# A change to a kernel

A Trainium2 kernel in Tile. Each change is traced through the code before it is run; then its result is given, and at the end why.

## The inputs

From the reference program:

~~~python
D_MODEL = 1024
BATCH = 1
SEQ = 512
DEPTH = 2
CHUNK = 64
N_META = 16
N_HEADS_A = 8
HEAD_DIM = 64
D_A = N_HEADS_A * HEAD_DIM
N_IDX_HEADS = 8
IDX_DIM = HEAD_DIM
TOPK_MAX = 256
POOL_WINDOWS = (2, 4, 8, 16)
N_POOL_GROUPS = len(POOL_WINDOWS)
D_B = D_MODEL // 2
POOL_GROUP_DIM = D_B // N_POOL_GROUPS
Q_BLOCK = 128
ROPE_THETA = 10000.0
EPS = 1e-6
NEG_INF = -1e30
IN_WIDTHS = (D_A, HEAD_DIM, HEAD_DIM, D_A, D_B, D_B, N_IDX_HEADS * IDX_DIM, IDX_DIM, N_IDX_HEADS, 2 * D_MODEL)
D_IN = sum(IN_WIDTHS)
kernel_name = 'hybrid_dsa_pool_gated_block'
_drawn_inputs = setup_inputs
def setup_inputs(seed: int = 0) -> dict:
    key = jax.random.key(seed)
    ks = jax.random.split(key, 12)
    def nrm(k, shape, scale):
        return scale * jax.random.normal(k, shape, jnp.float32)
    return {
        'x': nrm(ks[0], (BATCH, SEQ, D_MODEL), 1.0),
        'meta_tokens': nrm(ks[1], (N_META, D_MODEL), 1.0),
        'norm_gain': 1.0 + nrm(ks[2], (DEPTH, D_MODEL), 0.05),
        'w_in': nrm(ks[3], (DEPTH, D_MODEL, D_IN), D_MODEL ** -0.5),
        'q_norm_gain': 1.0 + nrm(ks[4], (DEPTH, HEAD_DIM), 0.05),
        'k_norm_gain': 1.0 + nrm(ks[5], (DEPTH, HEAD_DIM), 0.05),
        'pool_w': nrm(ks[6], (DEPTH, N_POOL_GROUPS, POOL_GROUP_DIM, POOL_GROUP_DIM), POOL_GROUP_DIM ** -0.5),
        'pool_b': nrm(ks[7], (DEPTH, D_B), 0.02),
        'pool_scale': 1.0 + nrm(ks[8], (DEPTH, D_B), 0.1),
        'w_branch_a': nrm(ks[9], (DEPTH, D_A, D_MODEL), D_A ** -0.5),
        'w_branch_b': nrm(ks[10], (DEPTH, D_B, D_MODEL), D_B ** -0.5),
        'w_out': nrm(ks[11], (DEPTH, D_MODEL, D_MODEL), D_MODEL ** -0.5),
    }
def setup_inputs(seed=0):
    import zlib
    import numpy as np
    out = dict(_drawn_inputs(seed))
    spreads = {}
    factors = {'q_norm_gain': 8.0, 'k_norm_gain': 8.0, 'pool_b': 6.016}
    for name, (base, spread) in spreads.items():
        noise = np.random.default_rng([zlib.crc32(name.encode()), seed]).standard_normal(out[name].shape)
        drawn = base * np.exp(spread * noise) if base else spread * noise
        out[name] = jnp.asarray(drawn.astype(out[name].dtype))
    for name, factor in factors.items():
        out[name] = (out[name] * factor).astype(out[name].dtype)
    return out
~~~

## The kernel

This version passes the check below. Parts that the changes do not touch are left out, as marked.

~~~python
from collections import deque
from contextlib import ExitStack
import concourse.bass as bass
import concourse.tile as tile
from concourse import mybir
from concourse._compat import with_exitstack
F32 = mybir.dt.float32
F32R = mybir.dt.float32r
AF = mybir.ActivationFunctionType
OP = mybir.AluOpType
AX = mybir.AxisListType
def mark(label):
    pass
D = 1024
KT = D // 128
T = 528
NM = 16
NH = 8
HD = 64
EPS = 1e-6
BIG = 1e30
TAKEN = -3e38
IDX_SCALE = (NH ** -0.5) * (HD ** -0.5)
TOK = [(0, 16), (16, 128), (144, 128), (272, 128), (400, 128)]
# ... lines 25 to 45 stand in the diff
    def bank(tag, dt=F32):
        return psum.tile([128, 512], dt, tag=tag, name=tag, bufs=BANKS[tag])
    def w_rows(w, c0, cols):
        return w.rearrange("(k p) e -> p k e", p=128)[:, :, c0:c0 + cols]
    chunks = []
    for l in range(2):
        wi = w_rows(w_in[l], 0, w_in.shape[2])
        chunks.append([(wi[:, :, 512:640], 0), (wi[:, :, 2688:2816], 128)])
        order = [2176, 2432, 1664, 1920, 1408, 1152, 0, 640, 896, 256, 3784, 4040, 4296, 4552]
# ... lines 55 to 60 left out
    raws, ready = {}, {}
    def w_load():
# ... lines 63 to 66 left out
        kt = chunks[c][0][0].shape[1]
        cols = 2048 // kt
        raws[c] = []
        for s in range(2):
            r = wpool.tile([128, kt // 2, cols], F32, tag="raw", name="raw", bufs=3)
            for src, o in chunks[c]:
                nc.sync.dma_start(r[:, :, o:o + src.shape[2]], src[:, s * kt // 2:(s + 1) * kt // 2, :])
            raws[c].append(r)
    prep_q = deque()
    def w_prep_enqueue():
        c = W["prep"]
        if c >= len(chunks):
            return
        W["prep"] += 1
        kt = chunks[c][0][0].shape[1]
        cols = 2048 // kt
# ... lines 83 to 108 stand in the diff
    rate = [1]
    def later(fn, n=2):
        pend.append((count[0] + n, fn))
    def pump(n=1):
        for _ in range(n):
            while fill:
                try:
                    next(fill[0])
                    break
# ... lines 118 to 144 stand in the diff
    def drain():
        while fill:
            pump()
    warm = one.tile([128, 1], F32, name="warm")
    ones = one.tile([128, 1], F32, name="ones")
    dve.memset(ones, 1.0)
    act.activation(warm, ones, AF.Exp)
    consts = one.tile([128, NCOL], F32, name="consts")
    par = one.tile([32, 128], F32, name="par")
    gains = one.tile([128, 2, 2, 64], F32, name="gains")
    xt = one.tile([128, 4, D], F32, tag="C", name="xt")
# ... lines 156 to 172 left out
    ctab = consts[:, 328:648].rearrange("p (t d) -> p t d", t=5)
    stab = consts[:, 648:968].rearrange("p (t d) -> p t d", t=5)
    identr = one.tile([128, 128], F32R, name="identr")
    act.copy(identr, ident)
    mhalf = one.tile([128, 1], F32, name="mhalf")
    dve.memset(mhalf, -0.5)
    parT = one.tile([128, 32], F32, name="parT")
    psc = one.tile([128, 8], F32, name="psc")
    res = one.tile([128, KT, T], F32, name="res")
# ... lines 182 to 185 left out
    wab = one.tile([128, 4, NH], F32, name="wab")
    wsg = one.tile([128, 4, NH], F32, name="wsg")
    Cq = one.tile([128, 5, 64], F32, name="Cq")
    Sq = one.tile([128, 5, 64], F32, name="Sq")
# ... lines 190 to 192 left out
    def small(n, name):
        return tmp.tile([128, n], F32, tag=f"sm{n}", name=name, bufs=6)
    def tables(l):
        gk = tmp.tile([128, 64], F32, tag="gk", name="gk", bufs=1)
        gp.tensor_scalar(gk, gains[:, 1, l], -0.125, None, op0=OP.mult)
        gq = gains[:, 0, l]
        def bc(g):
            return g[:, None, :].to_broadcast([128, 5, 64])
        def sw(g):
            return g.rearrange("p (a d) -> p a d", a=2)[:, None, ::-1, :].to_broadcast([128, 5, 2, 32])
        s4 = stab.rearrange("p t (a d) -> p t a d", a=2)
        for tab, g, w in ((Ck, gk, Sk), (Cq, gq, Sq)):
            gp.tensor_tensor(tab, ctab, bc(g), op=OP.mult)
            gp.tensor_tensor(w.rearrange("p t (a d) -> p t a d", a=2), s4, sw(g), op=OP.mult)
    def inv_rms(o, i, n):
        gp.tensor_scalar(o, i, 1.0 / n, EPS, op0=OP.mult, op1=OP.add)
        gp.tensor_tensor(o, o, mhalf[:o.shape[0], :1].to_broadcast(list(o.shape)), op=OP.pow)
    HT = {}
    def norm_half(l, hf, rstd):
        a, n = (0, HB) if hf == 0 else (HB, T - HB)
        rb = bank("a")
        for t in ((0, 1, 2) if hf == 0 else (3, 4)):
            s, m = TOK[t]
            pe.transpose(rb[:, s - a:s - a + m], rstd[:m, t:t + 1].to_broadcast([m, 128]), ident[:m, :m])
# ... lines 217 to 228 stand in the diff
        o = s - hf * HB
        hi, lo = HT[hf]
        ps = bank("d")
        for k in range(KT):
            for j, (h, ww) in enumerate(((hi, w[0]), (hi, w[1]), (lo, w[0]))):
                pe.matmul(ps[:m, :256], h[:, k, o:o + m], ww[:, k, :], start=k == 0 and j == 0,
                          stop=k == KT - 1 and j == 2)
        return ps
    def dense(w, mt_, hf, o, n, rhs, kt=KT):
        ps = bank("d")
        hi, lo = rhs
        wh, wl = w
        for k in range(kt):
            lh, ll = wh[:, k, mt_ * 128:(mt_ + 1) * 128], wl[:, k, mt_ * 128:(mt_ + 1) * 128]
            for j, (a, b) in enumerate(((lh, hi), (lh, lo), (ll, hi))):
                pe.matmul(ps[:, :n], a, b[:, k, o:o + n], start=k == 0 and j == 0, stop=k == kt - 1 and j == 2)
        return ps
    def swapped(ap, h):
        return ap.rearrange("p (h a d) -> p h a d", h=h, a=2)[:, :, ::-1, :]
    def kv_post(l, t, ps):
        s, m = TOK[t]
        p2 = ps[:m, :256].rearrange("p (g c) -> p g c", g=2)[:, :, 0:64]
        sq = tmp.tile([128, 64], F32, tag="tt", name="sq", bufs=6)
        ss = small(1, "ss")
        act.activation(sq[:m], ps[:m, 0:64], AF.Square, accum_out=ss[:m])
        rk = small(1, "rk")
        inv_rms(rk[:m], ss[:m], HD)
        t1 = tmp.tile([128, HB], F32, tag="tt", name="t1", bufs=6)
        t2 = tmp.tile([128, HB], F32, tag="tt", name="t2", bufs=6)
        v1 = t1[:m, :128].rearrange("p (g d) -> p g d", g=2)
        for g, (C, S) in enumerate(((Ck, Sk), (ctab, stab))):
            dve.tensor_tensor(v1[:, g], p2[:, g], C[:m, t], op=OP.mult)
            dve.tensor_tensor(t2[:m, 64 * g:64 * g + 64].rearrange("p (a d) -> p a d", a=2),
                              p2[:, g].rearrange("p (a d) -> p a d", a=2)[:, ::-1, :],
                              S[:m, t].rearrange("p (a d) -> p a d", a=2), op=OP.mult)
        if t:
            act.activation(V[:, t - 1, :], ps[:, 64:128], AF.Copy, scale=0.5)
            act.activation(wab[:, t - 1], ps[:, 192:200], AF.Abs, scale=IDX_SCALE)
            act.activation(wsg[:, t - 1], ps[:, 192:200], AF.Sign)
        else:
            act.activation(VM, ps[:m, 64:128], AF.Copy, scale=0.5)
            def meta_values():
                rp = bank("a")
                pe.matmul(rp[:, :64], repl, VM, start=True, stop=True)
# ... lines 273 to 285 stand in the diff
                pe.transpose(tp[:, j * 128:j * 128 + m], ks[:m, j, :], identr[:m, :m])
# ... lines 287 to 299 stand in the diff
            ss = small(4, "ss4")
# ... lines 301 to 324 stand in the diff
        for hh in range(4):
            h = 4 * g + hh
            r = tmp.tile([128, 544], F32, tag="L", name="r", bufs=LB)
            for o, w in KPARTS[i]:
                ps = bank("a")
                pe.matmul(ps[:, :w], qS[:, hh, :], KI[0][:, 0, o:o + w], start=True, stop=False)
# ... lines 331 to 355 stand in the diff
            dve.tensor_scalar(SC[i], SC[i], TAKEN, BIG, op0=OP.not_equal, op1=OP.mult)
            if i == 0:
                dve.memset(SC[0][0:64, n - 64:n], BIG)
        yield
    QS = {}
    SIL = {}
    split_q = []
    def attention(ensure):
# ... lines 364 to 390 stand in the diff
                dve.tensor_scalar(pms[i][:, 2 * j + hh, :], L[hh][:, 0:16], rs[:, hh:hh + 1], None, op0=OP.mult)
            st[u] = L
        def turn(u):
            i = u // 4
            L = st[u]
            pts = []
            for b0 in range(1, i + 2, 2):
                bs = [b for b in (b0, b0 + 1) if b <= i + 1]
                tp = bank("a")
                for x_, b in enumerate(bs):
                    for p in range(2):
                        c = (2 * x_ + p) * 128
                        pe.transpose(tp[:, c:c + 128], L[p][:, TOK[b][0]:TOK[b][0] + 128], ident)
                pt = tmp.tile([128, 4, 128], F32, tag="P", name="pt", bufs=3)
                act.copy(pt[:, :2 * len(bs)], tp[:, :256 * len(bs)].rearrange("p (a c) -> p a c", c=128))
                pts.append((bs, pt))
            st[u] = pts
        def values(u):
            i, j = divmod(u, 4)
            if j == 0:
                pvs[i] = bank("v")
            for bs, pt in st.pop(u):
                for x_, b in enumerate(bs):
                    for p in range(2):
                        pe.matmul(pvs[i][64 * p:64 * p + 64, j * 128:(j + 1) * 128], V[:, b - 1, :],
                                  pt[:, 2 * x_ + p, :], start=j == 0 and b == 1, stop=False, skip_group_check=True)
        def meta_turn(i):
            tp = bank("a")
            pe.transpose(tp[:, :128], pms[i].rearrange("p h c -> p (h c)"), ident)
            pt = tmp.tile([128, 128], F32, tag="ptm", name="ptm", bufs=1)
            act.copy(pt, tp[:, :128])
            pms[i] = pt
        def meta_values(i):
# ... lines 424 to 441 stand in the diff
                    meta_turn(u // 4)
            yield
    def meta_attn(qm):
        ps = bank("a")
# ... lines 446 to 451 stand in the diff
        act.activation(lt[:, :16], ps[:, :16], AF.Exp, scale=-1.0, bias=mn, accum_out=sm)
        yield
        rs = small(1, "mrs")
        dve.reciprocal(rs, sm)
        dve.tensor_scalar(lt[:, :16], lt[:, :16], rs, None, op0=OP.mult)
        yield
# ... lines 458 to 468 stand in the diff
        yield
    ss0 = one.tile([128, 5], F32, name="ss0")
    rstd = one.tile([128, 5], F32, name="rstd0")
    dve.memset(ss0, 1.0)
    junk = one.tile([128, D], F32, tag="Ahi", name="junk")
    junk2 = one.tile([128, D], F32, tag="D", name="junk2")
    def x_half(hf):
        a, n = (0, HB) if hf == 0 else (HB, T - HB)
        ts_ = (0, 1, 2) if hf == 0 else (3, 4)
        for t in ts_:
            s, m = TOK[t]
            src = mt if t == 0 else xt[:, t - 1, :]
            if t:
                act.activation(junk[:m], src, AF.Square, accum_out=ss0[:m, t:t + 1])
            else:
                dve.scalar_tensor_tensor(junk2[:m], src, 1.0, src, op0=OP.mult, op1=OP.mult,
                                         accum_out=ss0[:m, t:t + 1])
        c = slice(0, 3) if hf == 0 else slice(3, 5)
        inv_rms(rstd[:, c], ss0[:, c], D)
        for k in range(KT):
            tp = bank("d" if k % 2 else "a")
            for t in ts_:
                s, m = TOK[t]
                src = mt if t == 0 else xt[:, t - 1, :]
                pe.transpose(tp[:, s - a:s - a + m], src[:, k * 128:(k + 1) * 128], ident[:m, :m])
            (act.copy if k % 2 else dve.tensor_copy)(res[:, k, a:a + n], tp[:, :n])
    mark("start")
    tp = bank("a")
    pe.transpose(tp[:, :32], par, ident[:32, :32])
    dve.tensor_copy(parT, tp[:, :32])
    dve.tensor_scalar(psc, parT[:, 24:32], 0.5, None, op0=OP.mult)
    w_prep_enqueue()
    x_half(0)
    flush_prep()
    norm_half(0, 0, rstd)
    def second_half():
        x_half(1)
        tables(0)
        norm_half(0, 1, rstd)
    hooks = {2: second_half}
    for l in range(2):
        full = [(0, 0, HB, 0), (1, HB, T - HB, 0)]
        halves = full if l == 0 else [(0, 16, HB - 16, 16), (1, HB, T - HB, 0)]
# ... lines 512 to 538 stand in the diff
            index_queries(t, 1, w)
            group_done()
        if l == 0:
            qm = one.tile([128, NH, 16], F32R, name="qm")
        def queries(g):
            mark(f"{l}q")
            w = chunk()
            for t in range(0 if l == 0 else 1, 5):
                if t == 0:
# ... lines 548 to 554 stand in the diff
        for c in range(2):
            w = chunk()
            for mi in range(2):
                j = 2 * c + mi
                for hf, a, n, o in halves:
# ... lines 560 to 587 stand in the diff
                j = 2 * c + mi
                u = tmp.tile([128, 544], F32, tag="L", name="u", bufs=LB)
                gp.memset(u[:, 0:16], 0.0)
                for hf, a, n, o in full:
# ... lines 592 to 610 stand in the diff
        SIL["a"] = sa
        for c in range(2):
            w = chunk()
            for mi in range(2):
                j = 2 * c + mi
                for hf, a, n, o in halves:
# ... lines 617 to 623 stand in the diff
            tables(1)
        mark(f"{l}mergeb")
        zb = one.tile([128, KT, T], F32, tag="C", name="zb")
        ta = {}
        def merge(w, j0, dst):
            for mi in range(2):
                j = j0 + mi
                if dst is None:
                    ta[j] = tmp.tile([128, T], F32, tag="B", name="ta", bufs=9)
                for hf, a, n, o in halves:
                    ps = dense(w, mi, hf, o, n, HT[hf])
                    act.activation(ta[j][:, a:a + n] if dst is None else dst[:, j, a:a + n], ps[:, :n], AF.Tanh,
                                   scale=0.5)
# ... lines 637 to 664 stand in the diff
        for c in range(2):
            w = chunk()
            for mi in range(4):
                j = 4 * c + mi
# ... lines 669 to 675 stand in the diff
        alo = one.tile([128, 4, T], F32R, tag="Alo", name="alo")
        def splits():
# ... lines 678 to 690 stand in the diff
            nn = HB if hf == 0 else T - HB
            Z[hf] = (one.tile([128, KT, nn], F32R, tag=f"h{hf}hi", name=f"z{hf}hi"),
                     one.tile([128, KT, nn], F32R, tag=f"h{hf}lo", name=f"z{hf}lo"))
        for c in range(2):
            w = chunk()
            for mi in range(4):
                j = 4 * c + mi
                for hf, a, n, o in halves:
                    ps = dense(w, mi, hf, a, n, (ahi, alo), kt=4)
                    d = ta[j][:, a:a + n]
                    dve.scalar_tensor_tensor(d, d, 1.0, ps[:, :n], op0=OP.add, op1=OP.mult)
                    dve.tensor_add(d, d, zb[:, j, a:a + n])
                    act.copy(Z[hf][0][:, j, o:o + n], d)
                    gp.tensor_sub(Z[hf][1][:, j, o:o + n], d, f(Z[hf][0][:, j, o:o + n]))
# ... lines 705 to 707 left out
        if l == 0:
            sq = tmp.tile([128, 544], F32, tag="L", name="sqs", bufs=LB)
# ... lines 710 to 712 left out
            def out_group(w, mi, j, halves):
                for hf, a, n, o in halves:
                    ps = dense(w, mi, hf, o, n, Z[hf])
                    d = res[:, j, a:a + n]
                    dve.scalar_tensor_tensor(d, ps[:, :n], 0.5, d, op0=OP.mult, op1=OP.add)
                    if j == 0:
                        act.activation(sq[:, a:a + n], d, AF.Square)
                    else:
                        t = tmp.tile([128, HB], F32, tag="tt", name="tq", bufs=6)
                        act.activation(t[:, :n], d, AF.Square)
                        gp.tensor_tensor(sq[:, a:a + n], sq[:, a:a + n], t[:, :n], op=OP.add)
# ... lines 724 to 727 left out
                    s, m = TOK[t]
                    pe.matmul(sp[:m, t:t + 1], sq[:, s:s + m], ones, start=True, stop=True)
                    dve.tensor_copy(mm[:m, t:t + 1], sp[:m, t:t + 1])
                c = slice(0, 3) if hf == 0 else slice(3, 5)
                inv_rms(rstd[:, c], mm[:, c], D)
            for c in range(2):
                w = chunk()
                for mi in range(2):
# ... lines 736 to 746 stand in the diff
            hooks = {1: lambda: stats(1), 2: lambda: norm_half(1, 1, rstd)}
        else:
            for c in range(4):
                w = chunk()
                for t in range(1, 5):
                    s, m = TOK[t]
                    hf = 0 if t <= 2 else 1
                    o = s - hf * HB
                    tp = bank("a")
                    for b in range(2):
                        pe.transpose(tp[:, b * 128:(b + 1) * 128], res[:, 2 * c + b, s:s + 128], ident)
                    rt = tmp.tile([128, HB], F32, tag="tt", name="rt", bufs=6)
                    act.copy(rt[:, :256], tp[:, :256])
                    hi, lo = Z[hf]
                    ps = bank("d")
                    for k in range(KT):
                        for jj, (h, ww) in enumerate(((hi, w[0]), (hi, w[1]), (lo, w[0]))):
                            pe.matmul(ps[:, :256], h[:, k, o:o + m], ww[:, k, :], start=k == 0 and jj == 0,
                                      stop=k == KT - 1 and jj == 2)
                    ot = tmp.tile([128, HB], F32, tag="tt", name="ot", bufs=6)
                    dve.scalar_tensor_tensor(ot[:, :256], ps[:, :256], 0.5, rt[:, :256], op0=OP.mult, op1=OP.add)
# ... lines 768 to 770 left out
_OUT = (1, 512, 1024)
# ... lines 772 to 776 left out
def _tables():
    import numpy as np
    inv = np.array(_INV_FREQ, np.uint32).view(np.float32)
    ang = (np.arange(T, dtype=np.float32)[:, None] * inv[None, :]).astype(np.float64)
# ... lines 781 to 794 left out
def kernel(**inputs):
    import numpy as np
    import concourse.bacc as bacc
    from concourse.bass_utils import run_bass_kernel_spmd
# ... lines 799 to 803 left out
    given += [("rows", np.concatenate(rows)), ("head_gains", np.concatenate(heads)), ("tables", _tables())]
    for name, a in given:
        arrays[f"in_{name}_dram"] = a
        args.append(nc.dram_tensor(f"in_{name}_dram", a.shape, mybir.dt.from_np(a.dtype), kind="ExternalInput").ap())
    args.append(nc.dram_tensor("out_0_dram", _OUT, F32, kind="ExternalOutput").ap())
# ... lines 809 to 812 left out
~~~

## The check

Each version is built for the chip and then run in the instruction-level simulator with its race detector on. The run must end, and the outputs must be finite and agree with the reference within bounds. A version can fail by a data race, a semaphore race, a deadlock, NaN or inf, wrong values, a read of memory that it has not written, or a refusal by the build. The simulator fills memory that was never written with NaN and refuses most reads of bytes that still belong to an earlier tile. Tile gives a tile its slot at its first write; tiles of one tag take their slots in the order in which the code first writes them, while other ready work may be reordered; a deadlock over slots is found when the kernel is built.

## Change 1, to the kernel above

~~~diff
--- before.py
+++ after.py
@@ -25,21 +25,46 @@
 HB = 272
 NCOL = 968
 LB = 6
-LAG = 2
-R_TOPK = 1.25
-S_TOPK = 2
-R_ATT = 1.05
+R_ATT = 1.15
+FULL = 0.95
 NK = [144, 272, 400, 528]
 KPARTS = [[(0, 272)], [(0, 272)], [(0, 400)], [(0, 272), (272, 256)]]
+class Metered:
+    def __init__(self, engine, cost):
+        self.engine, self.cost, self.us = engine, cost, 0.0
+    def __getattr__(self, name):
+        fn = getattr(self.engine, name)
+        def call(*a, **k):
+            self.us += self.cost(name, *a)
+            return fn(*a, **k)
+        return call
+def cols(ap):
+    n = 1
+    for d in ap.shape[1:]:
+        n *= d
+    return n
+def pe_cost(name, out, a, b):
+    if name == "transpose":
+        return 0.056 if a.dtype == F32R else 0.107
+    n = cols(b)
+    if a.dtype == F32R:
+        return (n if n >= 256 else 4 * n) / 2400
+    return 4 * n / 2400 / (2 if out.shape[0] <= 64 else 1)
+def dve_cost(name, out, a=None, *rest):
+    if name == "memset":
+        return 0.1
+    n = max(cols(out), cols(a))
+    return 0.1 + n * (0.00052 if name in ("tensor_copy", "tensor_scalar") else 0.00104)
 @with_exitstack
 def tile_block(ctx: ExitStack, tc: tile.TileContext, x, meta, w_in, pool_w, w_a, w_b, w_out, rows, hgain, c_tab, out):
     nc = tc.nc
-    pe, act, dve, gp = nc.tensor, nc.scalar, nc.vector, nc.gpsimd
+    act, gp = nc.scalar, nc.gpsimd
+    pe, dve = Metered(nc.tensor, pe_cost), Metered(nc.vector, dve_cost)
     one = ctx.enter_context(tc.tile_pool(name="one", bufs=1))
     wpool = ctx.enter_context(tc.tile_pool(name="wpool", bufs=2))
     tmp = ctx.enter_context(tc.tile_pool(name="tmp", bufs=2))
     psum = ctx.enter_context(tc.tile_pool(name="psum", bufs=4, space=bass.MemoryType.PSUM))
-    ctx.enter_context(tc.manual_schedule(engines={mybir.EngineType.PE}))
+    ctx.enter_context(tc.manual_schedule(engines={mybir.EngineType.PE, mybir.EngineType.DVE}))
     def f(ap):
         return ap.bitcast(F32)
     BANKS = {"d": 3, "a": 4, "v": 1}
@@ -83,26 +108,29 @@
         hi = wpool.tile([128, kt, cols], F32R, tag="whi", name="whi")
         lo = wpool.tile([128, kt, cols], F32R, tag="wlo", name="wlo")
         ready[c] = (hi, lo)
-        def step(s):
-            r = raws[c][s]
+        def high(s):
             a, b = s * kt // 2, (s + 1) * kt // 2
-            act.copy(hi[:, a:b], r)
-            dve.tensor_sub(lo[:, a:b], r, f(hi[:, a:b]))
+            act.copy(hi[:, a:b], raws[c][s])
+        def low(s):
+            a, b = s * kt // 2, (s + 1) * kt // 2
+            dve.tensor_sub(lo[:, a:b], raws[c][s], f(hi[:, a:b]))
             if s == 1:
                 del raws[c]
                 w_load()
-        prep_q.append(lambda: step(0))
-        prep_q.append(lambda: step(1))
+        def second():
+            low(0)
+            high(1)
+        prep_q.extend((lambda: high(0), second, lambda: low(1)))
     def flush_prep():
         while prep_q:
             prep_q.popleft()()
-    def chunk():
+    def chunk(ahead=True):
         flush_prep()
         c = W["use"]
         W["use"] += 1
-        w = ready.pop(c)
-        w_prep_enqueue()
-        return w
+        if ahead:
+            w_prep_enqueue()
+        return ready.pop(c)
     pend = deque()
     fill = deque()
     count = [0]
@@ -118,27 +146,32 @@
                 except StopIteration:
                     fill.popleft()
     credit = [0.0]
-    anchors = deque()
-    def last_dve():
-        for ins in reversed(nc.cur_bb.bb.instructions):
-            if ins.engine == mybir.EngineType.DVE:
-                return ins
+    sel = deque()
+    spare, seen = [0.0], [0.0, 0.0]
     def group_done():
         count[0] += 1
-        anchors.append(last_dve())
-        if len(anchors) > LAG + 1:
-            anchors.popleft()
-        if prep_q:
-            prep_q.popleft()()
         due = [p for p in pend if p[0] <= count[0]]
         for p in due:
             pend.remove(p)
         for p in due:
             p[1]()
+        if prep_q:
+            prep_q.popleft()()
         credit[0] += rate[0]
         n = int(credit[0])
         credit[0] -= n
         pump(n)
+        spare[0] += FULL * (pe.us - seen[0]) - (dve.us - seen[1])
+        spare[0] = min(spare[0], 3.0)
+        seen[0], seen[1] = pe.us, dve.us
+        while spare[0] > 0 and sel:
+            before = dve.us
+            try:
+                next(sel[0])
+            except StopIteration:
+                sel.popleft()
+            spare[0] -= dve.us - before
+        seen[1] = dve.us
     def flush():
         while pend:
             pend.popleft()[1]()
@@ -217,12 +250,16 @@
         hi = one.tile([128, KT, n], F32R, tag=f"h{hf}hi", name=f"h{hf}hi")
         lo = one.tile([128, KT, n], F32R, tag=f"h{hf}lo", name=f"h{hf}lo")
         HT[hf] = (hi, lo)
-        for k in range(KT):
-            t = tmp.tile([128, HB], F32, tag="tt", name="t", bufs=6)
-            dve.scalar_tensor_tensor(t[:, :n], res[:, k, a:a + n], parT[:, l * 8 + k:l * 8 + k + 1], rb[:, :n],
-                                     op0=OP.mult, op1=OP.mult)
-            act.copy(hi[:, k], t[:, :n])
-            (gp if k % 2 else dve).tensor_sub(lo[:, k], t[:, :n], f(hi[:, k]))
+        ts_ = {}
+        for k in range(KT + 1):
+            if k < KT:
+                t = ts_[k] = tmp.tile([128, HB], F32, tag="tt", name="t", bufs=6)
+                dve.scalar_tensor_tensor(t[:, :n], res[:, k, a:a + n], parT[:, l * 8 + k:l * 8 + k + 1], rb[:, :n],
+                                         op0=OP.mult, op1=OP.mult)
+                act.copy(hi[:, k], t[:, :n])
+            if k:
+                t = ts_.pop(k - 1)
+                (dve if k % 2 else gp).tensor_sub(lo[:, k - 1], t[:, :n], f(hi[:, k - 1]))
     def tok_group(t, w):
         s, m = TOK[t]
         hf = 0 if t <= 2 else 1
@@ -273,13 +310,15 @@
                 for h in range(NH):
                     dve.tensor_scalar(BV[:, h // 2, h % 2, :], rp[:, :64], hmask[:, h:h + 1], None, op0=OP.mult)
             later(meta_values, 3)
-        dve.tensor_add(t1[:m, :128], t1[:m, :128], t2[:m, :128])
-        dve.tensor_scalar(t1[:m, :64], t1[:m, :64], rk[:m], None, op0=OP.mult)
+        gp.tensor_tensor(t1[:m, :128], t1[:m, :128], t2[:m, :128], op=OP.add)
         ks = tmp.tile([128, 4, 128], F32R, tag="P", name="ks", bufs=3)
         k4 = ks[:m].rearrange("p (g a) (b d) -> p g a b d", g=2, b=2)
         b1 = v1[:, :, None, :].to_broadcast([m, 2, 2, 64])
-        act.copy(k4[:, :, 0], b1)
-        dve.tensor_sub(k4[:, :, 1], b1, f(k4[:, :, 0]))
+        def second():
+            dve.tensor_scalar(t1[:m, :64], t1[:m, :64], rk[:m], None, op0=OP.mult)
+            act.copy(k4[:, :, 0], b1)
+        def third():
+            dve.tensor_sub(k4[:, :, 1], b1, f(k4[:, :, 0]))
         def trans():
             tp = bank("a", F32R)
             for j in range(4):
@@ -287,13 +326,19 @@
             t4 = f(tp).rearrange("p (g j c) -> p g j c", g=2, j=2)
             act.copy(KK[:, :, s:s + m], t4[:, 0, :, :m])
             act.copy(KI[0][:, :, s:s + m], t4[:, 1, :, :m])
-        later(trans, 4)
+        later(second, 1)
+        later(third, 2)
+        later(trans, 3)
     def q_post(t, ps, normed, dst):
         s, m = TOK[t]
         p3 = ps[:m, :256].rearrange("p (h d) -> p h d", h=4)
         t1 = tmp.tile([128, HB], F32, tag="tt", name="t1", bufs=6)
         t2 = tmp.tile([128, HB], F32, tag="tt", name="t2", bufs=6)
         v1 = t1[:m, :256].rearrange("p (h d) -> p h d", h=4)
+        C, S = (Cq[:m, t], Sq[:m, t]) if normed else (ctab[:m, t], stab[:m, t])
+        dve.tensor_tensor(v1, p3, C[:, None, :].to_broadcast([m, 4, 64]), op=OP.mult)
+        dve.tensor_tensor(t2[:m, :256].rearrange("p (h a d) -> p h a d", h=4, a=2), swapped(ps[:m, :256], 4),
+                          S.rearrange("p (a d) -> p a d", a=2)[:, None, :, :].to_broadcast([m, 4, 2, 32]), op=OP.mult)
         if normed:
             sq = tmp.tile([128, HB], F32, tag="tt", name="sq", bufs=6)
             act.activation(sq[:m, :256], ps[:m, :256], AF.Square)
@@ -301,24 +346,22 @@
             dve.tensor_reduce(ss[:m], sq[:m, :256].rearrange("p (h d) -> p h d", h=4), axis=AX.X, op=OP.add)
             rq = small(4, "rq")
             inv_rms(rq[:m], ss[:m], HD)
-            C, S = Cq[:m, t], Sq[:m, t]
-        else:
-            C, S = ctab[:m, t], stab[:m, t]
-        dve.tensor_tensor(v1, p3, C[:, None, :].to_broadcast([m, 4, 64]), op=OP.mult)
-        dve.tensor_tensor(t2[:m, :256].rearrange("p (h a d) -> p h a d", h=4, a=2), swapped(ps[:m, :256], 4),
-                          S.rearrange("p (a d) -> p a d", a=2)[:, None, :, :].to_broadcast([m, 4, 2, 32]), op=OP.mult)
         gp.tensor_tensor(t1[:m, :256], t1[:m, :256], t2[:m, :256], op=OP.add)
-        if normed:
-            dve.tensor_tensor(v1, v1, rq[:m, :, None].to_broadcast([m, 4, 64]), op=OP.mult)
         qs = tmp.tile([128, 4, 128], F32R, tag="P", name="qs", bufs=3)
-        act.copy(qs[:m, :, 0:64], v1)
-        dve.tensor_sub(qs[:m, :, 64:128], v1, f(qs[:m, :, 0:64]))
+        def second():
+            if normed:
+                dve.tensor_tensor(v1, v1, rq[:m, :, None].to_broadcast([m, 4, 64]), op=OP.mult)
+            act.copy(qs[:m, :, 0:64], v1)
+        def third():
+            dve.tensor_sub(qs[:m, :, 64:128], v1, f(qs[:m, :, 0:64]))
         def trans():
             tp = bank("a", F32R)
             for h in range(4):
                 pe.transpose(tp[:, h * 128:h * 128 + m], qs[:m, h, :], identr[:m, :m])
             act.copy(dst, f(tp).rearrange("p (h c) -> p h c", h=4)[:, :, :m])
-        later(trans, 4)
+        later(second, 1)
+        later(third, 2)
+        later(trans, 3)
     SC = {}
     def index_steps(i, g, qS):
         n = NK[i]
@@ -331,25 +374,28 @@
                 pe.matmul(ps[:, :w], qS[:, hh, :], KI[0][:, 1, o:o + w], start=False, stop=True)
                 e = min(w, n - o)
                 act.activation(r[:, o:o + e], ps[:, :e], AF.Relu, scale=wab[:, i, h:h + 1])
-            if h == 0:
-                SC[i] = tmp.tile([128, n], F32, tag=f"sc{i}", name=f"sc{i}", bufs=1)
-                dve.tensor_scalar(SC[i], r[:, :n], wsg[:, i, 0:1], 0.0, op0=OP.mult, op1=OP.add)
-            else:
-                dve.scalar_tensor_tensor(SC[i], r[:, :n], wsg[:, i, h:h + 1], SC[i], op0=OP.mult, op1=OP.add)
+            later(lambda h=h, r=r: accumulate(i, h, r), 1)
             yield
-        if g == 1:
+    def accumulate(i, h, r):
+        n = NK[i]
+        if h == 0:
+            SC[i] = tmp.tile([128, n], F32, tag=f"sc{i}", name=f"sc{i}", bufs=1)
+            dve.tensor_scalar(SC[i], r[:, :n], wsg[:, i, 0:1], 0.0, op0=OP.mult, op1=OP.add)
+        else:
+            dve.scalar_tensor_tensor(SC[i], r[:, :n], wsg[:, i, h:h + 1], SC[i], op0=OP.mult, op1=OP.add)
+        if h == NH - 1:
             dve.memset(SC[i][0:64, n - 64:n], -BIG)
+            if i % 2:
+                sel.append(topk_steps([i - 1, i]))
     def topk_steps(tiles):
         for rnd in range(16):
             m8 = {}
             for i in tiles:
                 m8[i] = small(8, "m8")
-                with tc.issue_after(anchors[0]):
-                    dve.max(m8[i], SC[i])
+                dve.max(m8[i], SC[i])
             yield
             for i in tiles:
-                with tc.issue_after(anchors[0]):
-                    dve.match_replace(SC[i], m8[i], SC[i], TAKEN)
+                dve.match_replace(SC[i], m8[i], SC[i], TAKEN)
             yield
         for i in tiles:
             n = NK[i]
@@ -364,27 +410,39 @@
         st, pvs, pms = {}, {}, {}
         def logits(u):
             i, j = divmod(u, 4)
-            n = NK[i]
-            mn, sm, rs = small(2, "mn"), small(2, "sm"), small(2, "rs")
             if j == 0:
                 ensure(i)
                 pms[i] = tmp.tile([128, NH, 16], F32, tag="pm", name="pm")
-            L = []
+            st[u] = []
             for hh in range(2):
                 h = 2 * j + hh
                 qS = QS[i, h // 4][:, h % 4, :]
-                lt = tmp.tile([128, 544], F32, tag="L", name="lt", bufs=LB)
-                L.append(lt)
                 for pi, (o, w) in enumerate(KPARTS[i]):
                     ps = bank("a")
                     pe.matmul(ps[:, :w], qS, KK[:, 0, o:o + w], start=True, stop=False)
                     pe.matmul(ps[:, :w], qS, KK[:, 1, o:o + w], start=False, stop=True)
-                    e = min(w, n - o)
-                    dve.tensor_tensor_reduce(lt[:, o:o + e], ps[:, :e], SC[i][:, o:o + e], 1.0,
-                                             3e38 if pi == 0 else mn[:, hh:hh + 1], op0=OP.add, op1=OP.min,
-                                             accum_out=mn[:, hh:hh + 1])
-                act.activation(lt[:, :n], lt[:, :n], AF.Exp, scale=-1.0, bias=mn[:, hh:hh + 1],
+                    st[u].append((hh, pi, o, w, ps))
+        def soft(u):
+            i, j = divmod(u, 4)
+            n = NK[i]
+            mn, sm = small(2, "mn"), small(2, "sm")
+            L = {}
+            for hh, pi, o, w, ps in st[u]:
+                if pi == 0:
+                    L[hh] = tmp.tile([128, 544], F32, tag="L", name="lt", bufs=LB)
+                e = min(w, n - o)
+                dve.tensor_tensor_reduce(L[hh][:, o:o + e], ps[:, :e], SC[i][:, o:o + e], 1.0,
+                                         3e38 if pi == 0 else mn[:, hh:hh + 1], op0=OP.add, op1=OP.min,
+                                         accum_out=mn[:, hh:hh + 1])
+            for hh in range(2):
+                act.activation(L[hh][:, :n], L[hh][:, :n], AF.Exp, scale=-1.0, bias=mn[:, hh:hh + 1],
                                accum_out=sm[:, hh:hh + 1])
+            st[u] = L, sm
+        def scale(u):
+            i, j = divmod(u, 4)
+            n = NK[i]
+            L, sm = st[u]
+            rs = small(2, "rs")
             dve.reciprocal(rs, sm)
             for hh in range(2):
                 act.activation(L[hh][:, 16:n], L[hh][:, 16:n], AF.Copy, scale=rs[:, hh:hh + 1])
@@ -424,18 +482,25 @@
             for j in range(4):
                 pe.matmul(pvs[i][:, j * 128:(j + 1) * 128], BV[:, j].rearrange("p a d -> p (a d)"), pms[i],
                           start=False, stop=True, skip_group_check=True)
+        def gated(i):
             s = TOK[i + 1][0]
             dst = SIL["a"][:, :, s:s + 128]
             dve.tensor_tensor(dst, pvs[i].rearrange("p (a c) -> p a c", a=4), dst, op=OP.mult)
             split_q.append((s, 128))
-        for u in range(-2, 17):
-            if u + 2 < 16:
-                logits(u + 2)
+        for u in range(-1, 17):
+            if u + 1 < 16:
+                logits(u + 1)
+            if 0 <= u < 16:
+                scale(u)
             if u >= 1:
                 values(u - 1)
                 if u % 4 == 0:
                     meta_values(u // 4 - 1)
             yield
+            if u + 1 < 16:
+                soft(u + 1)
+            if u >= 1 and u % 4 == 0:
+                gated(u // 4 - 1)
             if 0 <= u < 16:
                 turn(u)
                 if u % 4 == 3:
@@ -446,6 +511,7 @@
         q = qm.rearrange("p h c -> p (h c)")
         pe.matmul(ps[:, :16], q, KK[:, 0, 0:16], start=True, stop=False)
         pe.matmul(ps[:, :16], q, KK[:, 1, 0:16], start=False, stop=True)
+        yield
         mn, sm = small(1, "mmn"), small(1, "msm")
         lt = tmp.tile([128, 544], F32, tag="L", name="lt", bufs=LB)
         dve.tensor_reduce(mn, ps[:, :16], axis=AX.X, op=OP.min)
@@ -458,11 +524,12 @@
         tp = bank("a")
         pe.transpose(tp[:16, :128], lt[:, :16], ident)
         pt = tmp.tile([128, 4, 2, 16], F32, tag="P", name="pt", bufs=3)
-        dve.tensor_copy(pt[:16], tp[:16, :128].rearrange("p (a b c) -> p a b c", a=4, b=2))
+        act.copy(pt[:16], tp[:16, :128].rearrange("p (a b c) -> p a b c", a=4, b=2))
         yield
         pv = bank("v")
         for p in range(2):
             pe.matmul(pv[64 * p:64 * p + 64, :64], VM, pt[:16, :, p, :], start=True, stop=True)
+        yield
         dst = SIL["a"][:, :, 0:16]
         dve.tensor_tensor(dst, pv[:, :64].rearrange("p (a c) -> p a c", a=4), dst, op=OP.mult)
         split_q.append((0, 16))
@@ -512,27 +579,26 @@
         mark(f"{l}kv")
         wk = chunk()
         flush_prep()
-        w = chunk()
+        w = chunk(ahead=False)
         KI[0] = one.tile([128, 2, T], F32R, tag="C", name="KI")
         rate[0] = 3
-        held = []
         def index_queries(t, g, w):
             qi = tmp.tile([128, 4, 128], F32R, tag="B", name="qi", bufs=9)
-            q_post(t, tok_group(t, w), False, qi)
-            later(lambda: fill.append(index_steps(t - 1, g, qi)), 5)
+            ps = tok_group(t, w)
+            later(lambda: q_post(t, ps, False, qi), 1)
+            later(lambda: fill.append(index_steps(t - 1, g, qi)), 6)
         for e, (what, t) in enumerate((("k", 0), ("k", 1), ("k", 2), ("q", 1), ("q", 2), ("k", 3), ("k", 4),
                                        ("q", 3), ("q", 4))):
             if e in hooks:
                 hooks[e]()
             if what == "k":
-                held.append((t, tok_group(t, wk)))
-                if l or t >= 2:
-                    for tt, ps in held:
-                        kv_post(l, tt, ps)
-                    held.clear()
+                ps = tok_group(t, wk)
+                later(lambda t=t, ps=ps: kv_post(l, t, ps), 2 - t if l == 0 and t < 2 else 1)
             else:
                 index_queries(t, 0, w)
             group_done()
+            if e == 6:
+                w_prep_enqueue()
         mark(f"{l}qidx")
         w = chunk()
         for t in range(1, 5):
@@ -548,7 +614,8 @@
                     dst = qm[:, 4 * g:4 * g + 4, :]
                 else:
                     dst = QS[t - 1, g] = tmp.tile([128, 4, 128], F32R, tag="B", name="qq", bufs=9)
-                q_post(t, tok_group(t, w), True, dst)
+                ps = tok_group(t, w)
+                later(lambda t=t, ps=ps, dst=dst: q_post(t, ps, True, dst), 1)
                 group_done()
         mark(f"{l}gate_b")
         sb = one.tile([128, 4, T], F32, tag="D", name="silb")
@@ -560,28 +627,37 @@
                     ps = dense(w, mi, hf, o, n, HT[hf])
                     th = tmp.tile([128, HB], F32, tag="tt", name="th", bufs=6)
                     act.activation(th[:, :n], ps[:, :n], AF.Tanh, scale=0.5)
-                    dve.scalar_tensor_tensor(sb[:, j, a:a + n], th[:, :n], 1.0, ps[:, :n], op0=OP.add, op1=OP.mult)
+                    later(lambda th=th, ps=ps, j=j, a=a, n=n: dve.scalar_tensor_tensor(
+                        sb[:, j, a:a + n], th[:, :n], 1.0, ps[:, :n], op0=OP.add, op1=OP.mult), 1)
                     group_done()
         mark(f"{l}u_b")
         pw = one.tile([128, 4, 128], F32, tag="pw", name="pw")
         nc.sync.dma_start(pw, pool_w[l].rearrange("g c d -> c g d"))
         mhi = one.tile([128, 4, T], F32R, tag="Ahi", name="mhi")
         mlo = one.tile([128, 4, T], F32R, tag="Alo", name="mlo")
+        def finish(j, u, cur):
+            dve.scalar_tensor_tensor(cur[:, 16:544], cur[:, 16:544], 1.0 / (2 << j), u[:, 16:544], op0=OP.mult,
+                                     op1=OP.subtract)
         def mix(j, u, pj, l=l, pw=pw, sb=sb, mhi=mhi, mlo=mlo, halves=halves):
+            b = parT[:, 16 + 4 * l + j:17 + 4 * l + j]
+            s = psc[:, 4 * l + j:4 * l + j + 1]
+            pss = []
             for hf, a, n, o in halves:
                 ps = bank("a")
                 pe.matmul(ps[:, :n], pw[:, j, :], pj[:, 16 + a:16 + a + n], start=True, stop=True)
-                b = parT[:, 16 + 4 * l + j:17 + 4 * l + j]
-                s = psc[:, 4 * l + j:4 * l + j + 1]
-                d = sb[:, j, a:a + n]
-                dve.scalar_tensor_tensor(d, ps[:, :n], b, d, op0=OP.add, op1=OP.mult)
-                act.activation(mhi[:, j, a:a + n], d, AF.Copy, scale=s)
-                dve.scalar_tensor_tensor(mlo[:, j, a:a + n], d, s, f(mhi[:, j, a:a + n]), op0=OP.mult,
-                                         op1=OP.subtract)
+                pss.append(ps)
+            def second():
+                for (hf, a, n, o), ps in zip(halves, pss):
+                    d = sb[:, j, a:a + n]
+                    dve.scalar_tensor_tensor(d, ps[:, :n], b, d, op0=OP.add, op1=OP.mult)
+                    act.activation(mhi[:, j, a:a + n], d, AF.Copy, scale=s)
+            def third():
+                for hf, a, n, o in halves:
+                    dve.scalar_tensor_tensor(mlo[:, j, a:a + n], sb[:, j, a:a + n], s, f(mhi[:, j, a:a + n]),
+                                             op0=OP.mult, op1=OP.subtract)
+            later(second, 1)
+            later(third, 2)
         drain()
-        rate[0] = R_TOPK
-        fill.append(topk_steps([0, 1]))
-        fill.append(topk_steps([2, 3]))
         for c in (1, 0):
             w = chunk()
             for mi in (1, 0):
@@ -592,19 +668,17 @@
                     ps = dense(w, mi, hf, o, n, HT[hf])
                     act.copy(u[:, 16 + a:16 + a + n], ps[:, :n])
                     group_done()
-                cur, spare = u, None
+                cur, other = u, None
                 for e in range(j + 1):
                     d = 1 << e
                     lo_ = 2 * d - 1
-                    nxt = spare if spare is not None else tmp.tile([128, 544], F32, tag="L", name="us", bufs=LB)
+                    nxt = other if other is not None else tmp.tile([128, 544], F32, tag="L", name="us", bufs=LB)
                     gp.tensor_tensor(nxt[:, lo_:544], cur[:, lo_:544], cur[:, lo_ - d:544 - d], op=OP.add)
-                    spare = cur if cur is not u else None
+                    other = cur if cur is not u else None
                     cur = nxt
-                wnd = float(2 << j)
                 gp.tensor_tensor(cur[:, 16:32], cur[:, 16:32], rect[:, j, :], op=OP.mult)
-                dve.scalar_tensor_tensor(cur[:, 16:544], cur[:, 16:544], 1.0 / wnd, u[:, 16:544], op0=OP.mult,
-                                         op1=OP.subtract)
-                later(lambda j=j, u=u, cur=cur: mix(j, u, cur), 4)
+                later(lambda j=j, u=u, cur=cur: finish(j, u, cur), 2 + j // 2)
+                later(lambda j=j, u=u, cur=cur: mix(j, u, cur), 3 + j // 2)
         queries(0)
         mark(f"{l}gate_a")
         sa = one.tile([128, 4, T], F32, tag="D", name="sila")
@@ -617,7 +691,8 @@
                     ps = dense(w, mi, hf, o, n, HT[hf])
                     th = tmp.tile([128, HB], F32, tag="tt", name="th", bufs=6)
                     act.activation(th[:, :n], ps[:, :n], AF.Tanh, scale=0.5)
-                    dve.scalar_tensor_tensor(sa[:, j, a:a + n], th[:, :n], 1.0, ps[:, :n], op0=OP.add, op1=OP.mult)
+                    later(lambda th=th, ps=ps, j=j, a=a, n=n: dve.scalar_tensor_tensor(
+                        sa[:, j, a:a + n], th[:, :n], 1.0, ps[:, :n], op0=OP.add, op1=OP.mult), 1)
                     group_done()
         queries(1)
         if l == 0:
@@ -637,28 +712,17 @@
                     group_done()
         w = chunk()
         merge(w, 0, zb)
-        sel = list(fill)
-        fill.clear()
-        def both():
-            def select(n):
-                while n and sel:
+        def attend():
+            if l == 0:
+                yield from meta_attn(qm)
+            def ensure(i):
+                while len(sel) > (1 if i < 2 else 0):
                     try:
                         next(sel[0])
-                        n -= 1
                     except StopIteration:
-                        sel.pop(0)
-            if l == 0:
-                yield from meta_attn(qm)
-            part = 0.0
-            def ensure(i):
-                while len(sel) > (1 if i < 2 else 0):
-                    select(1)
-            for _ in attention(ensure):
-                part += S_TOPK
-                select(int(part))
-                part -= int(part)
-                yield
-        fill.append(both())
+                        sel.popleft()
+            yield from attention(ensure)
+        fill.append(attend())
         rate[0] = R_ATT
         for c in range(1, 4):
             merge(chunk(), 2 * c, zb)
@@ -669,7 +733,8 @@
                 for hf, a, n, o in halves:
                     ps = dense(w, mi, hf, a, n, (mhi, mlo), kt=4)
                     d = zb[:, j, a:a + n]
-                    dve.scalar_tensor_tensor(d, d, 1.0, ps[:, :n], op0=OP.add, op1=OP.mult)
+                    later(lambda d=d, ps=ps, n=n: dve.scalar_tensor_tensor(d, d, 1.0, ps[:, :n], op0=OP.add,
+                                                                           op1=OP.mult), 1)
                     if hf:
                         group_done()
         ahi = one.tile([128, 4, T], F32R, tag="Ahi", name="ahi")
@@ -678,13 +743,14 @@
             while split_q:
                 a, n = split_q.pop(0)
                 act.copy(ahi[:, :, a:a + n], sa[:, :, a:a + n])
-                dve.tensor_sub(alo[:, :, a:a + n], sa[:, :, a:a + n], f(ahi[:, :, a:a + n]))
+                later(lambda a=a, n=n: dve.tensor_sub(alo[:, :, a:a + n], sa[:, :, a:a + n], f(ahi[:, :, a:a + n])), 1)
         mark(f"{l}mergea")
         for c in range(4):
             merge(chunk(), 2 * c, None)
             splits()
         drain()
         splits()
+        flush()
         mark(f"{l}y_a")
         Z = {}
         for hf, a, n, o in halves:
@@ -736,11 +802,13 @@
                     out_group(w, mi, 2 * c + mi, halves)
             w2 = chunk()
             flush_prep()
-            w3 = chunk()
+            w3 = chunk(ahead=False)
             for hs in (halves[:1], halves[1:]):
                 for c, w in ((2, w2), (3, w3)):
                     for mi in range(2):
                         out_group(w, mi, 2 * c + mi, hs)
+                    if c == 2 and hs[0][0] == 1:
+                        w_prep_enqueue()
                 if hs[0][0] == 0:
                     later(lambda: stats(0), 1)
                     later(lambda: norm_half(1, 0, rstd), 2)
~~~

### Trace

1. Hunks in order.
 - Constants, `Metered` and cost functions: `pe` and `dve` become wrappers, and `manual_schedule` now covers PE and DVE.
 - `w_prep_enqueue`/`chunk`: weight split in three queued parts, tags whi/wlo/raw; `ahead=False` skips one enqueue.
 - `group_done`: due calls first, then prep, pump, and `sel` steps from spare DVE time.
 - `norm_half`: subtract runs one k behind, tag tt.
 - `kv_post`/`q_post`: split into `second`, `third`, `trans` by `later`; tag P.
 - `index_steps`: `accumulate` deferred one group; tags L, sc{i}.
 - `topk_steps`: plain DVE order. `attention`: logits, soft, scale and gated are split; banks a and v.
 - `meta_attn`: two more yields, and the `pt` copy goes to ACT.
 - kv loop: `held` is replaced by `later(..., 2 - t if l == 0 and t < 2 else 1)`.
 - Gates, mix, finish, merges, splits: DVE parts deferred; `flush()` added; out phase gains `w_prep_enqueue`.

2. Wrapper. `self.cost(name, *a)` receives positionals only. `dve_cost` takes out and a; memset returns before `a` is measured. `match_replace(SC[i], m8[i], SC[i], TAKEN)` gives out and m8, both shaped. `pe_cost` receives three positionals in every printed matmul and transpose. The local `cols = 2048 // kt` sits inside nested functions and does not shadow the module-level `cols` that the cost functions see. This closes.

3. `later` arithmetic, needed for everything below. `pend.append((count[0] + n, fn))`, and `group_done` begins `count[0] += 1` before it tests `p[0] <= count[0]`. So n=1 registered just before a `group_done` runs inside that very `group_done`. A call registered while due calls run, with n=1, runs at the next one.

4. Weight parts: prep steps are `high(0)`, `low(0)+high(1)`, `low(1)`. `chunk` flushes the queue before `ready.pop(c)`, so hi and lo are written in program order before use. With `ahead=False`, the skipped enqueue returns at `if e == 6: w_prep_enqueue()`, which is after the last "k" group (e=6) has used `wk`. Three weight sets therefore never compete for two slots there. This closes.

5. kv loop, l=0, by hand. Assume count 0 at entry; only relative values matter.
 - e=0, ("k",0): `ps = tok_group(0, wk)`; n = 2 - 0 = 2, due at 2. `group_done` makes count 1; nothing runs.
 - e=1, ("k",1): n = 2 - 1 = 1, due at 1+1 = 2. `group_done` makes count 2; `kv_post(0,0)` and `kv_post(0,1)` both run here.
 - e=2, ("k",2): the loop body starts with `if e in hooks: hooks[e]()`, and `hooks = {2: second_half}`, so `second_half` runs now.
 The question is what `kv_post` reads that `second_half` produces.

6. `kv_post` contains `for g, (C, S) in enumerate(((Ck, Sk), (ctab, stab)))` and then `dve.tensor_tensor(v1[:, g], p2[:, g], C[:m, t], op=OP.mult)`. For g=0 it reads `Ck[:16, 0]` and `Sk[:16, 0]` for t=0, and `Ck[:128, 1]`, `Sk[:128, 1]` for t=1. The writer is `tables(l)`: `for tab, g, w in ((Ck, gk, Sk), (Cq, gq, Sq))` with `gp.tensor_tensor(tab, ctab, bc(g), ...)`. Its printed calls are `tables(0)` inside `second_half` and `tables(1)` much later. The start sequence (`par` transpose, `w_prep_enqueue`, `x_half(0)`, `flush_prep`, `norm_half(0, 0, rstd)`) does not call it.

7. Could the old code have had the same order? There, `held` kept tiles 0 and 1 until `if l or t >= 2`, reached at e=2 after the hook, so `tables(0)` preceded all three `kv_post` calls. The new delays bring tiles 0 and 1 one group earlier, to e=1. To land at count 3, delays of 3 and 2 would have been needed; the code gives 2 and 1.

8. Can scheduling rescue it? DVE is now in written order, and Tile's dependencies follow program order. `tables(0)` comes after the read in the program, so it is a write-after-read that must wait for the read. No schedule lets the read see the table. The declarations of Ck and Sk lie in lines left out. An initial fill there is not shown, and even one could not contain layer 0's `gains` product, except by another copy of `tables`. On the printed lines, `kv_post(0, 0)` reads two tiles with no writer before it.

9. Remaining places, briefly. Index steps: fills arrive at counts 9, 10, 13, 14, 15, 16, 17, 18 with four steps each, three pumped per group. The backlog after each of counts 9 to 20 is 1, 2, 0, 0, 1, 2, 3, 4, 5, 6, 3, 0. gate_b ends at count 21, so `drain()` pumps none and deferred `accumulate` calls are done; at most three `r` tiles of tag L are waiting. This closes.

10. Tag P in l=0: ks0 and ks1 are written at count 3 and ks2 at 4, three live in three slots. At 5 the two `trans` calls stand earlier in `pend` than the next `second`, so they free first. This closes.

11. Tag L in u_b: j=3 is finished at 26 and mixed at 27; j=2 at 28 and 29. The live peak is five of six slots, when u2 and its two sums stand beside u3 and cur3. This closes.

12. Attention: `logits` for i=3 fills 2 × 2 = 4 "a" banks, all of the tag, and holds them over one yield. `soft` precedes `turn`, which wants the next "a" bank, and merge groups between them use "d". `gated(0)` comes at u=4 and the next `bank("v")` at u=5. This closes.

13. D tag in l=1: `third` of j=0 is due at count 34, the same count as the first deferred write to `sa`, but was registered earlier and runs first. This closes.

14. Weighing: the only fault found is certain on every schedule and lies near the start: layer 0's `kv_post` for tiles 0 and 1 reads Ck and Sk before `tables(0)` has been issued. The simulator holds NaN in never-written bytes and the check names such a read, so the forecast is a read of unwritten memory. NaN in the output is the same fault seen later, and a build refusal for a tile without a slot is a weaker alternative.

Verdict before the run: it reads memory that it has not written, or goes out of bounds (chance of passing: 4 in 100).

### Result

The version read memory that it had not written, or went out of bounds.

~~~text
RuntimeError: Attempt to read data for sbuf tensor Ck_111 (id: 29) accessed memory that's uninitialized
~~~

## Trying a fix

Steps 5 to 8 found this fault: `Ck_111` is the `Ck` tile that `kv_post` reads for tiles 0 and 1 before `tables(0)`. The repair must move those calls past the hook at e=2, and step 7 gives the delays, 3 and 2.

~~~diff
--- before.py
+++ after.py
@@ -594,5 +594,5 @@
             if what == "k":
                 ps = tok_group(t, wk)
-                later(lambda t=t, ps=ps: kv_post(l, t, ps), 2 - t if l == 0 and t < 2 else 1)
+                later(lambda t=t, ps=ps: kv_post(l, t, ps), 3 - t if l == 0 and t < 2 else 1)
             else:
                 index_queries(t, 0, w)
~~~

All three calls now run at count 3, after `tables(0)`. Two "d" banks stay held over `x_half(1)`, whose transposes take turns in the third. On tag P, `qs` of tile 1 comes at count 5 as the fourth tile and waits for the first transposes at count 6, which precede its DVE subtract in written order, so no cycle closes. Tag tt peaks at five. A later fault hidden so far is the main risk. Chance of passing: 76 in 100.

The patched version passed the check.

The pass confirms the cure: all three `kv_post` calls follow `tables(0)`, though the patched version was not run on a chip. It gives up the earlier start for tiles 0 and 1, holding two "d" banks longer. "Must" is too strong: issuing `tables(0)` before e=1's `group_done()` would also serve. Only odd k take turns in the third bank: `bank("d" if k % 2 else "a")`.

## Why change 1 failed

The deciding rule comes from the code: `kv_post` multiplies by `Ck` and `Sk`, and for layer 0's `kv_post` only `tables(0)` fills them among the printed lines (`tables(1)` comes much later), so it has to stand earlier in program order. Before the change the `held` list secured that, keeping tiles 0 and 1 until after the hook.

A chip (not run) would be harmed: the written order makes the multiplication use leftover bytes for layer 0's attention keys of tiles 0 and 1.

The trace in hindsight. Steps 5 to 7 decided it and hold, including the delays of 3 and 2 to reach count 3, which the patched version uses. Step 8 rested partly on left-out lines, the declarations of `Ck` and `Sk`; the message settles that `Ck` had no initial fill covering the bytes read, and leaves `Sk` unnamed. The trace named no second fault, and the patched version's run showed none.

To carry over. When a change puts calls under counted delays, work out the group in which each deferred reader runs and compare it with the point where the writer of what it reads is issued.
